# A change to a kernel

A Trainium2 kernel in Tile. Each change is traced through the code before it is run; then its result is given, and at the end why.

## The inputs

From the reference program:

~~~python
D_MODEL = 2048
BATCH = 1
SEQ = 128
DEPTH = 1
DEC_BATCH = 1
DEC_SEQ = 256
PAST_LEN = 128
GRID_W = 64
N_DIR = 2
A_W = D_MODEL // 2
B_W = D_MODEL - A_W
DK_A = 128
DV_A = 128
H_A = A_W // DV_A
DV_B = 256
DK_B = DV_B // 2
H_B = B_W // DV_B
CONV_W = 3
CHUNK = 64
FFN = 4 * D_MODEL
EPS = 1e-6
SPLIT_SIZES = (3 * A_W, A_W, N_DIR * H_A, N_DIR * H_A,
               H_B * DK_B, H_B * DK_B, B_W, B_W, N_DIR * H_B, N_DIR * H_B)
PROJ_W = sum(SPLIT_SIZES)
kernel_name = "hybrid_deltanet_mlstm_diffusion_step"
_drawn_inputs = setup_inputs
def setup_inputs(seed: int = 0) -> dict:
    key = jax.random.key(seed)
    ks = jax.random.split(key, 32)
    nrm = jax.random.normal
    d = D_MODEL
    dt = jnp.exp(jax.random.uniform(ks[17], (DEPTH, N_DIR, H_A), minval=np.log(1e-3), maxval=np.log(1e-1)))
    return {
        'x_prompt': nrm(ks[0], (BATCH, SEQ, d), jnp.float32),
        'x_sample': nrm(ks[1], (DEC_BATCH, DEC_SEQ, d), jnp.float32),
        'state_delta': 0.05 * nrm(ks[2], (DEC_BATCH, DEPTH, N_DIR, H_A, DK_A, DV_A), jnp.float32),
        'state_mlstm_C': 0.1 * nrm(ks[3], (DEC_BATCH, DEPTH, N_DIR, H_B, DK_B, DV_B), jnp.float32),
        'state_mlstm_n': 0.1 * nrm(ks[4], (DEC_BATCH, DEPTH, N_DIR, H_B, DK_B), jnp.float32),
        'state_mlstm_m': 0.5 * nrm(ks[5], (DEC_BATCH, DEPTH, N_DIR, H_B), jnp.float32),
        'c': nrm(ks[6], (DEC_BATCH, d), jnp.float32),
        'c_ctx': nrm(ks[7], (d,), jnp.float32),
        'w_ada': 0.5 * d ** -0.5 * nrm(ks[8], (DEPTH, d, 6 * d), jnp.float32),
        'b_ada': 0.01 * nrm(ks[9], (DEPTH, 6 * d), jnp.float32),
        'norm_mix_pre': 1.0 + 0.05 * nrm(ks[10], (DEPTH, d), jnp.float32),
        'norm_mix_post': 1.0 + 0.05 * nrm(ks[11], (DEPTH, d), jnp.float32),
        'norm_ffn_pre': 1.0 + 0.05 * nrm(ks[12], (DEPTH, d), jnp.float32),
        'norm_ffn_post': 1.0 + 0.05 * nrm(ks[13], (DEPTH, d), jnp.float32),
        'w_in': d ** -0.5 * nrm(ks[14], (DEPTH, d, PROJ_W), jnp.float32),
        'conv_w': CONV_W ** -0.5 * nrm(ks[15], (DEPTH, 3 * A_W, CONV_W), jnp.float32),
        'a_log': jnp.log(jax.random.uniform(ks[16], (DEPTH, N_DIR, H_A), minval=1.0, maxval=16.0)),
        'dt_bias': dt + jnp.log(-jnp.expm1(-dt)),
        'norm_a': 1.0 + 0.05 * nrm(ks[18], (DEPTH, DV_A), jnp.float32),
        'mlstm_ibias': -1.0 + 0.1 * nrm(ks[19], (DEPTH, N_DIR, H_B), jnp.float32),
        'mlstm_fbias': jax.random.uniform(ks[20], (DEPTH, N_DIR, H_B), minval=3.0, maxval=6.0),
        'norm_b': 1.0 + 0.05 * nrm(ks[21], (DEPTH, DV_B), jnp.float32),
        'w_out': d ** -0.5 * nrm(ks[22], (DEPTH, d, d), jnp.float32),
        'w_ffn1': d ** -0.5 * nrm(ks[23], (DEPTH, d, FFN), jnp.float32),
        'w_ffn2': FFN ** -0.5 * nrm(ks[24], (DEPTH, FFN, d), jnp.float32),
    }
def setup_inputs(seed=0):
    import zlib
    import numpy as np
    out = dict(_drawn_inputs(seed))
    spreads = {}
    factors = {'state_delta': 3.509,
     'state_mlstm_C': 8.0,
     'state_mlstm_n': 8.0,
     'state_mlstm_m': 8.0,
     'norm_mix_post': 3.918,
     'norm_ffn_pre': 3.9,
     'norm_ffn_post': 3.881,
     'norm_a': 5.056,
     'norm_b': 6.202}
    for name, (base, spread) in spreads.items():
        noise = np.random.default_rng([zlib.crc32(name.encode()), seed]).standard_normal(out[name].shape)
        drawn = base * np.exp(spread * noise) if base else spread * noise
        out[name] = __import__('jax').numpy.asarray(drawn.astype(out[name].dtype))
    for name, factor in factors.items():
        out[name] = (out[name] * factor).astype(out[name].dtype)
    return out
~~~

## The kernel

This version passes the check below. Parts that the changes do not touch are left out, as marked.

~~~python
import math
from contextlib import ExitStack
from types import SimpleNamespace
import numpy as np
import concourse.bacc as bacc
import concourse.bass as bass
import concourse.tile as tile
from concourse import mybir
from concourse.bass_utils import run_bass_kernel_spmd
from concourse.masks import make_identity
F32 = mybir.dt.float32
F32R = mybir.dt.float32r
BF16 = mybir.dt.bfloat16
ALU = mybir.AluOpType
AF = mybir.ActivationFunctionType
AX = mybir.AxisListType
PSUM = bass.MemoryType.PSUM
DRAM = bass.MemoryType.DRAM
P = 128
D = 2048
NK = D // P
NT = 3
TOK = NT * P
HA = 8
HB = 4
DVB = 256
FFN = 4 * D
EPS = 1e-6
NEG = -1e30
DKS = P ** -0.5
HP = 4000
ENG = {mybir.EngineType.PE, mybir.EngineType.DVE, mybir.EngineType.Activation}
DL, LL, VF, U0, U1 = 2, True, True, 6.0, 1.5
AH, NR, FQ = 1, 2, 'gpsimd'
T0, T1, T2, T3, T4, T5, T6 = 5.0, 2.0, 0.5, 0.5, 2.5, 1.8, 2.0
R1, R2, R3, ND2 = 1.5, 0.9, 0.3, 1
C_Q, C_K, C_V, C_AG = 0, 1024, 2048, 3072
C_GA = 4096
C_BQ, C_BK, C_BV, C_BO = 4128, 4640, 5152, 6176
C_GB = 7200
TSEL = ((0, 0, 128), (1, 128, 384))
def setup(S):
    nc, tc, A = S.nc, S.tc, S.A
    cp, tp = S.cp, S.tp
    c = S.c = SimpleNamespace()
    crow = tp.tile([32, P], F32, name="crow")
    nc.scalar.dma_start(crow[0:16], A.c_ctx.rearrange("(k p) -> k p", p=P))
    nc.scalar.dma_start(crow[16:32], A.c[0].rearrange("(k p) -> k p", p=P))
    S.xs = []
    for t in range(NT):
        x = S.p1.tile([P, D], F32, name=f"x{t}")
        nc.sync.dma_start(x, A.x_prompt[0] if t == 0 else A.x_sample[0, (t - 1) * P:t * P])
        S.xs.append(x)
    prow = tp.tile([P, P], F32, name="prow")
# ... lines 55 to 57 left out
    prow2 = tp.tile([32, P], F32, name="prow2")
    nc.scalar.dma_start(prow2[0:16], A.norm_mix_post[0].rearrange("(k p) -> k p", p=P))
    nc.scalar.dma_start(prow2[16:32], A.norm_ffn_post[0].rearrange("(k p) -> k p", p=P))
    c.ident = cp.tile([P, P], F32, name="ident")
    make_identity(nc, c.ident)
    c.ones = cp.tile([P, P], F32, name="ones")
    nc.vector.memset(c.ones, 1.0)
    zer = tp.tile([P, P], F32, name="zer")
    nc.vector.memset(zer, 0.0)
    c.tri, c.mneg = [], []
    for d in range(2):
        sgn = 1 if d == 0 else -1
        t = cp.tile([P, P], F32, name=f"tri{d}")
# ... lines 71 to 73 left out
        m = cp.tile([P, P], F32, name=f"mneg{d}")
# ... lines 75 to 77 left out
    c.nhalf = cp.tile([P, 1], F32, name="nhalf")
    nc.vector.memset(c.nhalf, -0.5)
    oh = tp.tile([P, 16], F32, name="oh")
    nc.vector.tensor_reduce(oh, c.ident.rearrange("p (j r) -> p r j", r=32)[:, 0:16, :], op=ALU.add, axis=AX.X)
    c.oh = cp.tile([P, 16], BF16, name="ohb")
    nc.vector.tensor_copy(c.oh, oh)
    ps = S.pm.tile([P, 512], F32, tag="m", name="ps_c")
    crs = tp.tile([32, P], F32, name="crs")
    nc.scalar.activation(crs, crow, AF.Silu)
    nc.tensor.transpose(ps[:, 0:32], crs, c.ident[0:32, 0:32])
    c.scz = cp.tile([P, NK, 32], F32, name="scz")
# ... lines 89 to 91 left out
    ps = S.pm.tile([P, 512], F32, tag="m", name="ps_p")
    nc.tensor.transpose(ps[:, 0:P], prow, c.ident)
    nc.tensor.transpose(ps[:, P:P + 32], prow2, c.ident[0:32, 0:32])
    c.pcol = cp.tile([P, P + 32], F32, name="pcol")
    nc.vector.tensor_copy(c.pcol, ps[:, 0:P + 32])
    c.scol = [cp.tile([P, NK, 2], F32, name=f"scol{i}") for i in range(2)]
    c.tcol = [cp.tile([P, NK, 2], F32, name=f"tcol{i}") for i in range(2)]
    c.gcol = [cp.tile([P, 2, NK], F32, name=f"gcol{i}") for i in range(2)]
def setup2(S):
    nc, A, c, cp = S.nc, S.A, S.c, S.cp
    c.cw = cp.tile([P, 24, 3], F32, name="cw")
    cwr = S.p1.tile([24, P, 3], F32, name="cwr")
    nc.scalar.dma_start(cwr, A.conv_w[0].rearrange("(b p) j -> b p j", p=P))
    ps = S.pm.tile([P, 512], F32, tag="m", name="ps_cw")
# ... lines 106 to 108 left out
    c.na = cp.tile([P, 1], F32, name="na")
    nc.scalar.dma_start(c.na, A.norm_a[0].rearrange("(p o) -> p o", o=1))
    c.nb = cp.tile([P, 2], F32, name="nb")
    nc.scalar.dma_start(c.nb, A.norm_b[0].rearrange("(b p) -> p b", p=P))
    c.alog = cp.tile([P, 16], F32, name="alog")
    nc.scalar.dma_start(c.alog, A.a_log[0].rearrange("d h -> (d h)").partition_broadcast(P))
    c.gbias = cp.tile([P, 32], F32, name="gbias")
    for i, ap in enumerate((A.dt_bias, A.mlstm_fbias, A.mlstm_ibias, A.state_mlstm_m)):
# ... lines 117 to 120 left out
        else:
            c.m0b = cp.tile([P, 8], F32, name="m0b")
            nc.scalar.dma_start(c.m0b, src.partition_broadcast(P))
    c.m0row = cp.tile([64, 1], F32, name="m0row")
# ... lines 125 to 127 left out
def ada_mod(S, sec, k0, m, pv):
# ... lines 129 to 135 left out
    tmp = S.wk.tile([P, m, 2], F32, tag="adatmp", name="adatmp")
    nc.vector.tensor_tensor(tmp, pv, bias, op=ALU.add)
# ... lines 138 to 143 left out
def ada_cols(S, ps, n):
    nc = S.nc
    row = S.wk.tile([P, 256], F32, tag="modrow", name="modrow", bufs=1)
    nc.scalar.copy(row[:, 0:n], ps[:, 0:n])
    if S.ahead:
        yield
    pt = S.pa.tile([P, 512], F32, tag="a", name="ps_col")
    for i in range(n // P):
        nc.tensor.transpose(pt[:, i * P:i * P + P], row[:, i * P:i * P + P], S.c.ident)
    t = S.wk.tile([P, 4, n // P, 2], F32, tag="modcol", name="modcol")
    nc.vector.tensor_copy(t, pt[:, 0:n].rearrange("p (i j r) -> p j i r", j=4, r=32)[:, :, :, 0:2])
    return t
def ada_steps(S, units, n):
# ... lines 157 to 160 left out
    ps = S.pa.tile([P, 512], F32, tag="a", name="ps_ada")
    def products(k, raw):
        for kk in range(kn):
            for u in range(nu):
                j = u * npar + (k + kk) % npar
                nc.tensor.matmul(ps[32 * j:32 * j + 32, 0:n], lhsT=c.scz[:, k + kk, :],
                                 rhs=raw[:, kk, u * n:u * n + n], start=k + kk < npar, stop=k + kk >= NK - npar)
    held = []
    for k in range(0, NK, kn):
        if S.fr:
            raw, eng = S.fr.tile([P, kn, nu * n], F32, tag="fr", name="raw_f", bufs=NR), getattr(nc, FQ)
        else:
            raw, eng = S.wp.tile([P, kn, nu * n], F32, tag="raw", name="raw_ada", bufs=S.nraw), nc.sync
# ... lines 174 to 189 left out
    for u, (sec, c0) in enumerate(units):
        s = S.wk.tile([P, m, 2], F32, tag="modsum", name="modsum")
        nc.vector.tensor_tensor(s, t[:, 2 * u], t[:, 2 * u + 1], op=ALU.add)
        ada_mod(S, sec, c0 // P, m, s)
def ada_vec(S, sec, c0):
# ... lines 195 to 197 left out
    acc = S.av.tile([P, 2, 512], F32, tag="adav", name="adav", bufs=1)
    for kt in range(NK):
        if kt % 2 == 0:
            raw = S.wp.tile([P, 2, 512], F32, tag="raw", name="raw_av", bufs=S.nraw)
# ... lines 202 to 212 left out
    ps = S.pa.tile([P, 512], F32, tag="a", name="ps_av")
# ... lines 214 to 217 left out
    pv = S.wk.tile([P, 4, 2], F32, tag="modsum4", name="modsum4")
    for h in range(2):
        nc.vector.tensor_copy(pv[:, 2 * h:2 * h + 2, :].rearrange("p i v -> p v i"), t[:, 2 * h:2 * h + 2, :, 0])
    ada_mod(S, sec, c0 // P, 4, pv)
def fill(S, n=None):
    if n is None:
        S.credit += S.rate
        n = int(S.credit)
        S.credit -= n
    while n > 0 and S.todo:
        try:
            next(S.todo[0])
            n -= 1
        except StopIteration:
            S.todo.pop(0)
            n -= 1
def push(S, split, products, i, kc):
    S.loads.append((split, lambda w: products(i, kc, w), []))
    advance(S, *S.depth)
def advance(S, nl, ns):
    while len(S.loads) > nl or len(S.splits) > ns:
        if len(S.loads) > nl:
            split, products, then = S.loads.pop(0)
            S.splits.append((split(), products, then))
        while len(S.splits) > ns:
            w, products, then = S.splits.pop(0)
            products(w)
            for f in then:
                f()
def after(S, f):
    if S.loads or S.splits:
        (S.loads or S.splits)[-1][2].append(f)
    else:
        f()
def chain(S, gen):
    S.chains.append([0.0, gen])
def weave(S, us):
    for q in (S.chains, S.side):
        left = us
        while q and left > 0:
            ch = q[0]
            ch[0] -= left
            left = 0.0
            while ch[0] <= 0:
                try:
                    ch[0] += next(ch[1])
                except StopIteration:
                    q.remove(ch)
                    left = -ch[0]
                    break
def finish(S, done=None):
    while (done not in S.done) if done else (S.chains or S.side):
        weave(S, 0.5)
def drain(S, left):
    while len(S.todo) > left:
        fill(S, 1)
def ada_later(S, sec, nvec=0):
    for i in range(2):
        if i < 2 - nvec:
            S.todo.append(ada_steps(S, [(sec, 1024 * i + 256 * u) for u in range(4)], 256))
        else:
            S.todo.extend(ada_vec(S, sec, 1024 * i + 512 * h) for h in range(2))
def gate_step(S, i):
    gate_rows(S, i)
    yield
def gate_rows(S, i):
    nc, c = S.nc, S.c
    ps = S.pa.tile([P, 512], F32, tag="a", name="ps_gr")
    nc.tensor.transpose(ps[0:32, 0:P], c.gcol[i].rearrange("p v k -> p (v k)"), c.ident)
    g = S.wk.tile([32, P], F32, tag="grow", name="grow", bufs=1)
    nc.vector.tensor_copy(g, ps[0:32, 0:P])
    nc.sync.dma_start(S.gpd[i].rearrange("v (k p) -> (v k) p", p=P), g)
def rstd_of(S, ss, n, inv, tag):
    nc = S.nc
    v = S.wk.tile([P, n], F32, tag=tag + "v", name=tag + "v")
    nc.vector.tensor_scalar(v, ss, inv, EPS, op0=ALU.mult, op1=ALU.add)
    r = S.wk.tile([P, n], F32, tag=tag + "r", name=tag + "r")
    nc.gpsimd.tensor_tensor(r, v, S.c.nhalf.to_broadcast([P, n]), op=ALU.pow)
    return r
def build_hT(S, xs, kt, which, diag=None):
    nc, c = S.nc, S.c
    ps = S.pm.tile([P, 512], F32, tag="m", name="ps_hT")
# ... lines 300 to 305 left out
    h = S.wk.tile([P, TOK], F32, tag="hfull", name="hfull")
# ... lines 307 to 312 left out
def diag_of(S, r, t):
    d = S.wk.tile([P, P], F32, tag="diag", name="diag", bufs=3)
    S.nc.vector.tensor_scalar(d, S.c.ident, r, None, op0=ALU.mult)
    return d
def alloc_act(S):
    hh = [[S.hp.tile([P, 8, TOK], F32R, tag=f"h{a}{b}", name=f"h{a}{b}") for b in range(2)] for a in range(2)]
    return lambda kt: (hh[kt // 8][0][:, kt % 8, :], hh[kt // 8][1][:, kt % 8, :])
def wchunk(S, srcs, kn):
    nc = S.nc
    n = sum(ap.shape[1] for ap in srcs)
    raw = S.wp.tile([P, kn, n], F32, tag="raw", name="raw", bufs=S.nraw)
    o = 0
    for ap in srcs:
        m = ap.shape[1]
        nc.sync.dma_start(raw[:, :, o:o + m], ap.rearrange("(k p) n -> p k n", p=P))
        o += m
    return lambda: wsplit(S, raw, kn, n)
def wsplit(S, raw, kn, n):
    nc = S.nc
    hi = S.wp.tile([P, kn, n], F32R, tag="whi", name="whi")
    nc.scalar.copy(hi, raw)
    lo = S.wp.tile([P, kn, n], F32R, tag="wlo", name="wlo")
    nc.vector.tensor_tensor(lo, raw, hi.bitcast(F32), op=ALU.subtract)
    return hi, lo
def gemm(S, fm, wsrc, kcs, act, evac, psum=None, kn=2, between=None):
    nc = S.nc
    psum = psum or (lambda s: S.pg.tile([P, 512], F32, tag="g", name="ps_g"))
    ps = [None] * 4
    def products(i, kc, hi, lo):
        ns = hi.shape[2] // P if fm else NT
        last = i == len(kcs) - 1
        sk = [(s, kk) for s in range(ns) for kk in range(kn)]
        if last or not S.lolate:
            order = [(s, kk, p) for s, kk in sk for p in range(3)]
        else:
            order = [(s, kk, p) for s, kk in sk for p in range(2)] + [(s, kk, 2) for s, kk in sk]
        for s, kk, p in order:
            if ps[s] is None:
                ps[s] = psum(s)
            w = slice(s * P, s * P + P)
            a, b = act(kn * kc + kk)[p == 0], (hi, lo)[p == 2]
            st, sp = (i, kk, p) == (0, 0, 0), last and (kk, p) == (kn - 1, 2)
            if fm:
                nc.tensor.matmul(ps[s][:, 0:TOK], lhsT=b[:, kk, w], rhs=a, start=st, stop=sp)
            else:
                nc.tensor.matmul(ps[s], lhsT=a[:, w], rhs=b[:, kk, :], start=st, stop=sp)
            if sp:
                evac(s, ps[s])
            weave(S, (TOK if fm else 512) / 2400)
        fill(S)
    for i, kc in enumerate(kcs):
        if between:
            between(i)
        push(S, wchunk(S, wsrc(kc), kn), lambda i, kc, w: products(i, kc, *w), i, kc)
def wcols(w, c0, n=512, kn=2):
    return lambda kc: [w[kc * kn * P:(kc + 1) * kn * P, c0:c0 + n]]
def phase1(S):
    nc, tc, A, c = S.nc, S.tc, S.A, S.c
    S.hT = alloc_act(S)
    S.bqk = [S.mp.tile([P, 2, TOK], F32, tag=f"bqk{h}", name=f"bqk{h}") for h in range(HB)]
    S.vaug = [S.mp.tile([P, HB, DVB + 1], F32, tag=f"vaug{t}", name=f"vaug{t}") for t in range(NT)]
    p1 = S.p1
    xs = S.xs
    ss = p1.tile([P, NT], F32, name="ssx")
    for t in range(NT):
        junk = p1.tile([P, D], F32, tag="junk", name="junk", bufs=1)
# ... lines 379 to 381 left out
    bo = [[p1.tile([P, 512], F32, name=f"bo{n}{t}") for t in range(NT)] for n in range(2)]
    gT = p1.tile([P, TOK], F32, name="gT")
    w_in = A.w_in[0]
    pieces = [(0, 1), (1, 1)] + [(k, 2) for k in range(2, NK, 2)]
    NP = len(pieces)
    S.todo = [ada_steps(S, [(0, P * k), (1, P * k)], P * kn) for k, kn in pieces]
    S.rate = 2.0
    for p, (k0, kn) in enumerate(pieces):
# ... lines 390 to 392 left out
        else:
            drain(S, NP - 1 - p)
        def acc(dst, src):
            if p == 0:
                nc.scalar.copy(dst, src)
            else:
                nc.vector.tensor_tensor(dst, src, dst, op=ALU.add)
# ... lines 400 to 406 left out
        ps = S.pm.tile([P, 512], F32, tag="m", name="ps_gates")
# ... lines 408 to 425 left out
        def bo_evac(s, ps, n):
            acc(bo[n][s], ps)
            if p == NP - 1:
                nc.scalar.activation(bo[n][s], bo[n][s], AF.Sigmoid)
                nc.sync.dma_start(S.gbd[s][:, n * 512:n * 512 + 512], bo[n][s])
# ... lines 431 to 433 left out
GW = 96
def setup3(S, p1):
    nc, A = S.nc, S.A
    w = p1.tile([P, NK, GW], F32, name="wg")
    nc.gpsimd.memset(w, 0.0)
    nc.scalar.dma_start(w[:, :, 0:32], A.w_in[0, :, C_GA:C_GA + 32].rearrange("(k p) n -> p k n", p=P))
    nc.scalar.dma_start(w[:, :, 32:48], A.w_in[0, :, C_GB:C_GB + 16].rearrange("(k p) n -> p k n", p=P))
    hi = p1.tile([P, NK, GW], F32R, name="wgh")
    nc.scalar.copy(hi, w)
    lo = p1.tile([P, NK, GW], F32R, name="wgl")
    nc.vector.tensor_tensor(lo, w, hi.bitcast(F32), op=ALU.subtract)
    return hi, lo
def gates_cols(S, gT):
    nc = S.nc
    ps = S.pm.tile([P, 512], F32, tag="m", name="ps_gc")
    for t in range(NT):
        nc.tensor.transpose(ps[:, 48 * t:48 * t + 48], gT[0:48, t * P:(t + 1) * P], S.c.ident[0:48, 0:48])
    gt = S.ga.tile([P, NT, 48], F32, name="gt")
    nc.vector.tensor_copy(gt, ps[:, 0:144].rearrange("p (t n) -> p t n", t=NT))
    return gt
def rows3(S, nat, n, name):
    nc = S.nc
    pad = S.ga.tile([P, NT, 80], F32, name=name + "p")
    nc.vector.memset(pad, 0.0)
    rest = nat
    for i in range(3):
        b = S.ga.tile([P, NT, n], BF16, tag="r3b", name="r3b")
        nc.vector.tensor_copy(b, rest)
        nc.vector.tensor_copy(pad[:, :, 32 * i:32 * i + n], b)
        if i < 2:
            nxt = S.ga.tile([P, NT, n], F32, tag="r3r", name="r3r", bufs=2)
            nc.vector.tensor_tensor(nxt, rest, pad[:, :, 32 * i:32 * i + n], op=ALU.subtract)
            rest = nxt
    ps = S.pm.tile([P, 512], F32, tag="m", name="ps_r3")
# ... lines 468 to 470 left out
def spread(S, ps, rows, r):
    S.nc.tensor.matmul(ps, lhsT=S.c.oh[0:80, r:r + 1].to_broadcast([80, P]), rhs=rows, start=True, stop=True)
def gates(S, gt):
    nc, c, gp = S.nc, S.c, S.gp
    G = S.G = SimpleNamespace()
    T = lambda n, name: gp.tile([P, NT, n], F32, name=name)
    X = lambda n, name: S.ga.tile([P, NT, n], F32, name=name)
# ... lines 478 to 488 left out
    ea = S.ga.tile([P, 16], F32, name="gea")
# ... lines 490 to 508 left out
    ps = S.pm.tile([P, 512], F32, tag="m", name="ps_cum")
# ... lines 510 to 524 left out
    B = X(8, "bcum")
# ... lines 526 to 532 left out
    G.gcr = gp.tile([80, TOK], BF16, name="gcr")
    nc.vector.tensor_copy(G.gcr, rows3(S, G.gc, 16, "gcr"))
    G.apad = S.ga.tile([P, NT, 64], F32, name="apad")
# ... lines 536 to 539 left out
    ps = S.pm.tile([P, 512], F32, tag="m", name="ps_arow")
    for t in range(NT):
        nc.tensor.matmul(ps[0:64, t * P:(t + 1) * P], lhsT=G.apad[:, t, :], rhs=c.ident, start=True, stop=True)
    arow = S.ga.tile([64, TOK], F32, name="arow")
    nc.vector.tensor_copy(arow, ps[0:64, 0:TOK])
    mrow = S.ga.tile([64, TOK], F32, name="mrow")
# ... lines 546 to 555 left out
    ps = S.pm.tile([P, 512], F32, tag="m", name="ps_mcol")
# ... lines 557 to 564 left out
    G.nmr = S.ga.tile([80, TOK], BF16, name="nmr")
    nc.vector.tensor_copy(G.nmr, rows3(S, nM, 8, "nmr"))
    mtp = S.ga.tile([P, 8], F32, name="mtp")
# ... lines 568 to 574 left out
def mlstm_head(S, h):
    nc, c, G, wk = S.nc, S.c, S.G, S.ml
    qT, kT = S.bqk[h][:, 0, :], S.bqk[h][:, 1, :]
    cn = wk.tile([P, 2, DVB + 1], F32, tag="cn", name="cn")
# ... lines 579 to 581 left out
    qk = wk.tile([P, 5, P], F32, tag="qk", name="qk")
    p0 = S.pm.tile([P, 512], F32, tag="m", name="ps_qk0")
# ... lines 584 to 586 left out
    kn = wk.tile([P, P], F32, tag="kn", name="kn")
    nc.vector.tensor_copy(kn, p0[:, P:2 * P])
    p1 = S.pm.tile([P, 512], F32, tag="m", name="ps_qk1")
# ... lines 590 to 594 left out
    def weights(d):
        col = 32 * d + h
        dh = 4 * d + h
        pb = S.pm.tile([P, 512], F32, tag="m", name="ps_nm")
        spread(S, pb[:, 0:TOK], G.nmr, dh)
        E = wk.tile([P, 4, P], F32, tag="E", name="E")
# ... lines 601 to 607 left out
        eM = wk.tile([P, 2, P], F32, tag="eM", name="eM")
        nc.scalar.activation(eM, pb[:, P:TOK].rearrange("p (a b) -> p a b", a=2), AF.Exp, bias=c.m0b[:, dh:dh + 1])
        last = P - 1 if d == 0 else 0
        ksc = wk.tile([P, 1], F32, tag="ksc", name="ksc")
# ... lines 612 to 618 left out
        qs = wk.tile([P, 2, P], F32, tag="qs", name="qs")
        nc.vector.scalar_tensor_tensor(qs, in0=qT[:, P:TOK].rearrange("p (a b) -> p a b", a=2), scalar=DKS, in1=eM,
                                       op0=ALU.mult, op1=ALU.mult)
        ks = wk.tile([P, P], F32, tag="ks", name="ks")
        nc.vector.tensor_scalar(ks, kn, ksc, None, op0=ALU.mult)
        return E, eM, qs, ks, i, j, dh
    def apply(d, E, eM, qs, ks, i, j, dh):
        pc = S.pm.tile([P, 512], F32, tag="m", name="ps_cn")
        nc.tensor.matmul(pc[:, 0:DVB + 1], lhsT=ks, rhs=S.vaug[0][:, h, :], start=True, stop=True)
        cf = wk.tile([P, DVB + 1], F32, tag="cf", name="cf")
# ... lines 629 to 631 left out
        for it in range(NT):
            pn = S.pm.tile([P, 512], F32, tag="m", name="ps_num")
# ... lines 634 to 642 left out
            den = wk.tile([P, 1], F32, tag="den", name="den", bufs=3)
# ... lines 644 to 659 left out
    ss = wk.tile([P, NT], F32, tag="mss", name="mss")
    for t in range(NT):
        junk = wk.tile([P, DVB], F32, tag="mjunk", name="mjunk")
        nc.scalar.activation(junk, hs[t], AF.Square, accum_out=ss[:, t:t + 1])
    r = rstd_of(S, ss, NT, 1.0 / DVB, "rm")
    gb = wk.tile([P, NT, DVB], F32, tag="gb", name="gb")
    for t in range(NT):
        nc.sync.dma_start(gb[:, t, :], S.gbd[t][:, h * DVB:(h + 1) * DVB])
        nc.vector.scalar_tensor_tensor(hs[t], in0=hs[t], scalar=r[:, t:t + 1], in1=gb[:, t, :],
                                       op0=ALU.mult, op1=ALU.mult)
def split_T(S, tiles, ncol, dst):
    nc, c = S.nc, S.c
    ps = S.pm.tile([P, 512], F32, tag="m", name="ps_yT")
    for t in range(NT):
        nc.tensor.transpose(ps[:, t * P:(t + 1) * P], tiles[t], c.ident)
    hi, lo = dst
    nc.scalar.activation(hi, ps[:, 0:TOK], AF.Copy, scale=ncol)
    nc.vector.scalar_tensor_tensor(lo, in0=ps[:, 0:TOK], scalar=ncol, in1=hi.bitcast(F32),
                                   op0=ALU.mult, op1=ALU.subtract)
def conv_silu(S, ps, blk, dst):
    nc, c = S.nc, S.c
    w = lambda j: c.cw[:, blk, j:j + 1]
    tmp = S.de.tile([P, TOK], F32, tag="cv", name="cv", bufs=2)
    nc.scalar.activation(tmp, ps[:, 0:TOK], AF.Copy, scale=w(1))
    pv = ps[:, 0:TOK].rearrange("p (s n) -> p s n", n=64)
    tv = tmp.rearrange("p (s n) -> p s n", n=64)
    nc.vector.scalar_tensor_tensor(tv[:, :, 1:64], in0=pv[:, :, 0:63], scalar=w(0), in1=tv[:, :, 1:64],
                                   op0=ALU.mult, op1=ALU.add)
    nc.vector.scalar_tensor_tensor(tv[:, :, 0:63], in0=pv[:, :, 1:64], scalar=w(2), in1=tv[:, :, 0:63],
                                   op0=ALU.mult, op1=ALU.add)
    nc.vector.scalar_tensor_tensor(tmp[:, 64:65], in0=ps[:, 63:64], scalar=w(0), in1=tmp[:, 64:65],
                                   op0=ALU.mult, op1=ALU.add)
    nc.vector.scalar_tensor_tensor(tmp[:, 63:64], in0=ps[:, 64:65], scalar=w(2), in1=tmp[:, 63:64],
                                   op0=ALU.mult, op1=ALU.add)
    nc.scalar.activation(dst, tmp, AF.Silu)
def delta_static(S):
    nc, dl = S.nc, S.dl
    S.Tm = [dl.tile([P, 6, P], F32, name=f"Tm{d}", bufs=1) for d in range(2)]
    S.Nc = dl.tile([P, 6, 64], F32, name="Nc", bufs=1)
    S.tA = dl.tile([P, 13, 32], F32, name="tA", bufs=1)
    S.X = dl.tile([NI, 32, 32], F32, name="X", bufs=1)
    for t in S.Tm + [S.Nc, S.tA]:
        nc.gpsimd.memset(t, 0.0)
NI = 52
DMA_SCRATCH = 1024
LAY = 32 * 13 * 4 * 32 + 32 * 13 * 32
def lay_rows(d):
    a = d[0:P * 13 * 32]
    return bass.AP(a.tensor, a.offset, [[13 * 32, P], [32 * 32, 13], [1, 32]])
def lay_items(d):
    a = d[0:NI * 1024]
    return bass.AP(a.tensor, a.offset, [[32 * 32, NI], [13 * 32, 32], [1, 32]])
def delta_qk(S, Q, q):
    w_in = S.A.w_in[0]
    def evac(s, ps):
        if s == 0:
            if q > 1:
                finish(S, f"rest{q - 2}")
            Q.sqk = S.de.tile([P, 4, TOK], F32, tag="slq", name="slq", bufs=2)
        conv_silu(S, ps, 8 * (s // 2) + 2 * q + s % 2, Q.sqk[:, s, :])
    gemm(S, True, lambda kp: [w_in[kp * 256:(kp + 1) * 256, o + 256 * q:o + 256 * q + 256] for o in (C_Q, C_K)],
         range(8), S.hT, evac)
def delta_v(S, Q, q):
    def evac(s, ps):
        if s == 0:
            Q.sv = S.de.tile([P, 2, TOK], F32, tag="slv", name="slv", bufs=2)
        conv_silu(S, ps, 16 + 2 * q + s, Q.sv[:, s, :])
    gemm(S, True, wcols(S.A.w_in[0], C_V + 256 * q, 256, 4), range(4), S.hT, evac, kn=4)
def delta_first(S, Q, q):
    Q.qT = [Q.sqk[:, h, :] for h in range(2)]
    Q.kT = [Q.sqk[:, 2 + h, :] for h in range(2)]
    Q.col = lambda g, d, t, h: g[:, t, 8 * d + 2 * q + h:8 * d + 2 * q + h + 1]
    Q.pt = lambda nm: S.pm.tile([P, 512], F32, tag="m", name=nm)
    yield T0
    yield from delta_prep(S, Q, q, Q.sqk)
    S.side.append([0.0, delta_sub(S, Q, q)])
def delta_rest(S, Q, q):
    while f"sub{q}" not in S.done:
        yield 0.2
    yield from delta_levels(S, Q)
    yield from delta_scan(S, Q, q)
    delta_norm(S, q)
    S.done.add(f"rest{q}")
def delta_prep(S, Q, q, sqk):
    nc, c, G, dl = S.nc, S.c, S.G, S.dl
    qT, kT, col, pt = Q.qT, Q.kT, Q.col, Q.pt
    ps = pt("ps_ss")
    for i in range(4):
        sq = S.de.tile([P, TOK], F32, tag="cv", name="sq", bufs=2)
        nc.scalar.activation(sq, sqk[:, i, :], AF.Square)
        yield T3
        for t in range(NT):
            nc.tensor.matmul(ps[:, 3 * i + t:3 * i + t + 1], lhsT=sq[:, t * P:(t + 1) * P], rhs=c.ones[:, 0:1],
                             start=True, stop=True)
    ss = dl.tile([P, 12], F32, tag="ss", name="ss")
    nc.vector.tensor_scalar(ss, ps[:, 0:12], EPS, None, op0=ALU.add)
    pw = dl.tile([P, 12], F32, tag="pw", name="pw")
    nc.gpsimd.tensor_tensor(pw, ss, c.nhalf.to_broadcast([P, 12]), op=ALU.pow)
    nc.vector.tensor_scalar(S.rq[:, 2 * q:2 * q + 2, :], pw[:, 0:6].rearrange("p (h t) -> p h t", h=2), DKS, None,
                            op0=ALU.mult)
    nk = dl.tile([P, 6], F32, tag="nk", name="nk")
    nc.vector.tensor_tensor(nk, ss[:, 6:12], pw[:, 6:12], op=ALU.mult)
    nc.vector.tensor_tensor(pw[:, 6:12], pw[:, 6:12], pw[:, 6:12], op=ALU.mult)
    w = dl.tile([P, 2, 2, NT], F32, tag="w", name="w")
    wn = dl.tile([P, 2, 2, NT], F32, tag="wn", name="wn")
    for d in range(2):
        bv = G.beta[:, :, 8 * d + 2 * q:8 * d + 2 * q + 2].rearrange("p t h -> p h t")
        nc.vector.tensor_tensor(w[:, d], bv, pw[:, 6:12].rearrange("p (h t) -> p h t", h=2), op=ALU.mult)
    nc.vector.tensor_scalar(wn, w, -1.0, None, op0=ALU.mult)
    Am = [dl.tile([P, 6, P], F32, tag=f"Am{d}", name=f"Am{d}", bufs=2) for d in range(2)]
    at = [[None, None] for _ in range(2)]
    qe = [[None, None] for _ in range(2)]
    for h in range(2):
        pG, pP = pt("ps_G"), pt("ps_P")
        for t in range(NT):
            tt = slice(t * P, (t + 1) * P)
            nc.tensor.matmul(pG[:, tt], lhsT=kT[h][:, tt], rhs=kT[h][:, tt], start=True, stop=True)
            nc.tensor.matmul(pP[:, tt], lhsT=kT[h][:, tt], rhs=qT[h][:, tt], start=True, stop=True)
        for d in range(2):
            pb = pt("ps_bc")
            spread(S, pb[:, 0:TOK], G.gcr, 8 * d + 2 * q + h)
            DT = dl.tile([P, NT, P], F32, tag="DT", name="DT", bufs=2)
            for t in range(NT):
                nc.vector.scalar_tensor_tensor(DT[:, t, :], in0=pb[:, t * P:(t + 1) * P], scalar=col(G.gc, d, t, h),
                                               in1=c.mneg[d], op0=ALU.subtract, op1=ALU.min)
            nc.scalar.activation(DT, DT, AF.Exp)
            eg = dl.tile([P, 2 * P], F32, tag="eg", name="eg", bufs=1)
            nc.scalar.activation(eg, pb[:, P:TOK], AF.Exp)
            for t in range(NT):
                nc.vector.scalar_tensor_tensor(Am[d][:, 3 * h + t, :], in0=pG[:, t * P:(t + 1) * P],
                                               scalar=wn[:, d, h, t:t + 1], in1=DT[:, t, :], op0=ALU.mult, op1=ALU.mult)
            at[h][d] = S.da.tile([P, NT, P], F32, tag="at", name="at", bufs=8)
            nc.vector.tensor_tensor(at[h][d], pP[:, 0:TOK].rearrange("p (t n) -> p t n", t=NT), DT, op=ALU.mult)
            qe[h][d] = dl.tile([P, 2 * P], F32, tag="qe", name="qe", bufs=8)
            nc.vector.tensor_tensor(qe[h][d], qT[h][:, P:TOK], eg, op=ALU.mult)
            yield T4
    Q.w, Q.Am, Q.at, Q.qe, Q.nk = w, Am, at, qe, nk
def delta_sub(S, Q, q):
    nc, dl, Am = S.nc, S.dl, Q.Am
    dA, dX = [S.dr.tile([LAY], F32, tag=f"dA{i}", name=f"dA{i}") for i in range(2)]
    tA, X = S.tA, S.X
    for b in range(4):
        bb = slice(32 * b, 32 * b + 32)
        nc.vector.transpose(tA[bb, 0:6, :], Am[0][bb, :, bb])
        nc.scalar.copy(tA[bb, 6:12, :], Am[1][bb, :, bb])
    nc.sync.dma_start(lay_rows(dA), tA)
    nc.sync.dma_start(X, lay_items(dA))
    yield U0
    tmp = dl.tile([NI, 256], F32, tag="Xt", name="Xt", bufs=1)
    for j in range(1, 31):
        n = 31 - j
        tv = tmp[:, 0:n * j].rearrange("p (a b) -> p a b", b=j)
        nc.vector.tensor_tensor(tv, X[:, j + 1:32, j:j + 1].to_broadcast([NI, n, j]),
                                X[:, j:j + 1, 0:j].to_broadcast([NI, n, j]), op=ALU.mult)
        nc.vector.tensor_tensor(X[:, j + 1:32, 0:j], X[:, j + 1:32, 0:j], tv, op=ALU.add)
        if j % 2 == 0:
            yield U1
    nc.vector.memset(X.rearrange("p a b -> p (a b)")[:, 0:1024:33], 1.0)
    nc.sync.dma_start(lay_items(dX), X)
    Q.Nx = S.dl.tile([P, 13, 32], F32, tag="Nx", name="Nx", bufs=1)
    nc.sync.dma_start(Q.Nx, lay_rows(dX))
    yield U0
    S.done.add(f"sub{q}")
def delta_levels(S, Q):
    nc, dl, Am, pt, Nx = S.nc, S.dl, Q.Am, Q.pt, Q.Nx
    Tm, Nc = S.Tm, S.Nc
    Nd = [Nx[:, 0:6, :], dl.tile([P, 6, 32], F32, tag="Nd1", name="Nd1", bufs=1)]
    for b in range(4):
        bb = slice(32 * b, 32 * b + 32)
        nc.vector.transpose(Tm[0][bb, :, bb], Nd[0][bb])
        nc.vector.transpose(Nd[1][bb], Nx[bb, 6:12, :])
        nc.scalar.copy(Tm[1][bb, :, bb], Nx[bb, 6:12, :])
        nc.vector.tensor_copy(Nc[bb, :, 32 * (b % 2):32 * (b % 2) + 32], Nd[b // 2][bb])
    sl = lambda o, n=32: slice(o, o + n)
    v6 = lambda ps, n: ps[:, 0:6 * n].rearrange("p (u c) -> p u c", u=6)
    pw_ = pt("ps_w32")
    W = v6(pw_, 32)
    for u in range(6):
        for p in range(2):
            lo, hi = sl(64 * p), sl(64 * p + 32)
            nc.tensor.matmul(W[hi, u, :], lhsT=Am[0][lo, u, hi], rhs=Nd[0][lo, u, :], start=True, stop=True)
            nc.tensor.matmul(W[lo, u, :], lhsT=Am[1][hi, u, lo], rhs=Nd[1][hi, u, :], start=True, stop=True)
    Ws = dl.tile([P, 6, 32], F32, tag="Ws", name="Ws", bufs=1)
    nc.vector.tensor_copy(Ws, W)
    yield T5
    pT, pN = pt("ps_t32"), pt("ps_n32")
    T32, N32 = v6(pT, 32), v6(pN, 32)
    for u in range(6):
        for p in range(2):
            lo, hi = sl(64 * p), sl(64 * p + 32)
            nc.tensor.matmul(T32[lo, u, :], lhsT=Ws[hi, u, :], rhs=Tm[0][hi, u, hi], start=True, stop=True)
            nc.tensor.matmul(T32[hi, u, :], lhsT=Ws[lo, u, :], rhs=Tm[1][lo, u, lo], start=True, stop=True)
        a, b = sl(32), sl(64)
        nc.tensor.matmul(N32[a, u, :], lhsT=Tm[0][a, u, a], rhs=Ws[a, u, :], start=True, stop=True)
        nc.tensor.matmul(N32[b, u, :], lhsT=Tm[1][b, u, b], rhs=Ws[b, u, :], start=True, stop=True)
    for p in range(2):
        lo, hi = sl(64 * p), sl(64 * p + 32)
        nc.vector.tensor_copy(Tm[0][lo, :, hi], T32[lo])
        nc.scalar.copy(Tm[1][hi, :, lo], T32[hi])
    nc.vector.tensor_copy(Nc[sl(32), :, 0:32], N32[sl(32)])
    nc.scalar.copy(Nc[sl(64), :, 32:64], N32[sl(64)])
    yield T5
    lo, hi = sl(0, 64), sl(64, 64)
    W = v6(pt("ps_w64"), 64)
    for u in range(6):
        nc.tensor.matmul(W[hi, u, :], lhsT=Am[0][lo, u, hi], rhs=Nc[lo, u, :], start=True, stop=True)
        nc.tensor.matmul(W[lo, u, :], lhsT=Am[1][hi, u, lo], rhs=Nc[hi, u, :], start=True, stop=True)
    W64 = dl.tile([P, 6, 64], F32, tag="DT", name="W64", bufs=2)
    nc.vector.tensor_copy(W64, W)
    yield T5
    T = v6(pt("ps_t64"), 64)
    for u in range(6):
        nc.tensor.matmul(T[lo, u, :], lhsT=W64[hi, u, :], rhs=Tm[0][hi, u, hi], start=True, stop=True)
        nc.tensor.matmul(T[hi, u, :], lhsT=W64[lo, u, :], rhs=Tm[1][lo, u, lo], start=True, stop=True)
    nc.vector.tensor_copy(Tm[0][lo, :, hi], T[lo])
    nc.scalar.copy(Tm[1][hi, :, lo], T[hi])
    yield T5
def delta_scan(S, Q, q):
    nc, c, G = S.nc, S.c, S.G
    kT, col, pt, w, at, qe, nk, sv = Q.kT, Q.col, Q.pt, Q.w, Q.at, Q.qe, Q.nk, Q.sv
    chains = [(d, h) for d in range(2) for h in range(2)]
    vn, kd, S0 = [], {}, {}
    for h in range(2):
# ... lines 883 to 887 left out
        v = S.da.tile([P, NT, P], F32, tag="vn", name="vn", bufs=2)
# ... lines 889 to 891 left out
        for d in range(2):
            for t in (0, 1 + d):
                kd[d, h, t] = S.da.tile([P, P], F32, tag="kd", name="kd", bufs=8)
                nc.scalar.activation(kd[d, h, t], pk[:, t * P:(t + 1) * P], AF.Copy, scale=col(G.kdf, d, t, h))
            S0[d, h] = S.da.tile([P, P], F32, tag="S0", name="S0", bufs=4)
# ... lines 897 to 899 left out
    for step in range(3):
# ... lines 901 to 905 left out
        else:
# ... lines 907 to 913 left out
            for i, (d, h) in enumerate(chains):
                t = tof(d)
                r[d, h] = S.da.tile([P, P], F32, tag="r", name="r", bufs=4)
# ... lines 917 to 923 left out
        for i, (d, h) in enumerate(chains):
            t = tof(d)
            v = vv[d, h, t] = S.da.tile([P, P], F32, tag="vv", name="vv", bufs=12)
# ... lines 927 to 931 left out
        if step < 2:
# ... lines 933 to 936 left out
            for i, (d, h) in enumerate(chains):
                t = tof(d)
                Sn = S.da.tile([P, P], F32, tag="Sn", name="Sn", bufs=4)
# ... lines 940 to 947 left out
    for h in range(2):
# ... lines 949 to 960 left out
        for t in range(NT):
            junk = S.da.tile([P, P], F32, tag="r", name="ojunk", bufs=4)
            nc.scalar.activation(junk, pv[:, t, :], AF.Square, accum_out=S.ssA[:, hh, t:t + 1])
        yield T2
def delta_norm(S, q):
    nc = S.nc
    rv = S.rq[:, 2 * q:2 * q + 2, :]
    f = S.da.tile([P, 2, NT], F32, tag="f", name="f")
    nc.vector.tensor_tensor(f, rv, rv, op=ALU.mult)
    nc.vector.tensor_tensor(f, f, S.ssA[:, 2 * q:2 * q + 2, :], op=ALU.mult)
    r = rstd_of(S, f.rearrange("p h t -> p (h t)"), 6, 1.0 / P, "rd")
    nc.vector.tensor_tensor(S.fA[:, 2 * q:2 * q + 2, :], r.rearrange("p (h t) -> p h t", h=2), rv, op=ALU.mult)
def ag_block(S, n, at4=None):
    nc, c = S.nc, S.c
    ga = []
    def evac(s, ps):
        if s == 0:
            finish(S, f"rest{n + 1}")
            ga.append(S.de.tile([P, NT, 512], F32, tag="slq", name="ga", bufs=2))
        nc.scalar.activation(ga[0][:, s, :], ps, AF.Silu)
    gemm(S, False, wcols(S.A.w_in[0], C_AG + 512 * n), range(8), S.hT, evac, between=at4)
    return ga
def yA_finish(S, n, ga):
    nc, c = S.nc, S.c
    ga = ga[0]
    for i in range(4):
        h = 4 * n + i
        hs = slice(h * P, (h + 1) * P)
        for t in range(NT):
            nc.vector.scalar_tensor_tensor(S.yA[:, t, hs], in0=S.yA[:, t, hs], scalar=S.fA[:, h, t:t + 1],
                                           in1=ga[:, t, i * P:(i + 1) * P], op0=ALU.mult, op1=ALU.mult)
        split_T(S, [S.yA[:, t, hs] for t in range(NT)], c.na, S.yT(h))
def mid(S):
    nc, tc, A, c = S.nc, S.tc, S.A, S.c
    S.x1 = [S.fp.tile([P, D], F32, name=f"x1_{t}") for t in range(NT)]
    mp = S.fp
    drain(S, 9 + ND2)
    gp1 = [mp.tile([P, D], F32, tag=("ah", "al")[v], name=f"gp1_{v}", bufs=2) for v in range(2)]
    xr = [mp.tile([P, D], F32, tag=f"y2_{t}", name=f"xr{t}") for t in range(NT)]
    ss = mp.tile([P, NT, 4], F32, name="ssm")
    def evac(s, ps, n):
        cs = slice(n * 512, n * 512 + 512)
        junk = mp.tile([P, 512], F32, tag="fj", name="midj", bufs=2)
        nc.scalar.activation(junk, ps, AF.Square, accum_out=ss[:, s, n:n + 1])
        nc.vector.tensor_tensor(S.x1[s][:, cs], ps, gp1[min(s, 1)][:, cs], op=ALU.mult)
    def load(n, i):
        if i in (4, 5):
            cs = slice(n * 512, n * 512 + 512)
            nc.sync.dma_start(gp1[i - 4][:, cs], S.gpd[0][i - 4][cs].partition_broadcast(P))
        if n > 0 and i == 6:
            t = n - 1
            nc.sync.dma_start(xr[t], A.x_prompt[0] if t == 0 else A.x_sample[0, (t - 1) * P:t * P])
# ... lines 1013 to 1018 left out
    S.hT = alloc_act(S)
    ss2 = mp.tile([P, NT, 2], F32, name="ss2")
    diag, r2 = [], []
    for t in range(NT):
        s1 = S.wk.tile([P, 1], F32, tag="s1", name="s1")
# ... lines 1024 to 1031 left out
    for t in range(NT):
        s2 = S.wk.tile([P, 1], F32, tag="s1", name="s2")
# ... lines 1034 to 1042 left out
def ffn(S):
    nc, tc, A, c = S.nc, S.tc, S.A, S.c
    fp = S.fp
    y2 = [fp.tile([P, D], F32, tag=f"y2_{t}", name=f"y2_{t}") for t in range(NT)]
    w1, w2 = A.w_ffn1[0], A.w_ffn2[0]
    NC = FFN // 1024
    psum_dn = lambda s: S.pm.tile([P, 512], F32, tag="m", name="ps_dn")
    act = {}
    gp2 = []
    def up(ch):
        hi = fp.tile([P, 8, TOK], F32R, tag="ah", name="ah", bufs=2)
        lo = fp.tile([P, 8, TOK], F32R, tag="al", name="al", bufs=2)
        def evac(s, ps, b):
            i = 4 * b + s
            rl = fp.tile([P, TOK], F32, tag="rl", name="rl", bufs=3)
            nc.scalar.activation(rl, ps[:, 0:TOK], AF.Relu)
            nc.scalar.activation(hi[:, i, :], rl, AF.Square)
            nc.gpsimd.tensor_tensor(rl, rl, rl, op=ALU.mult)
            nc.vector.tensor_tensor(lo[:, i, :], rl, hi[:, i, :].bitcast(F32), op=ALU.subtract)
# ... lines 1062 to 1064 left out
    ss = fp.tile([P, NT, 4], F32, name="ssf")
    def down(ch):
        def evac(s, ps, n):
            dst = y2[s][:, n * 512:n * 512 + 512]
            if ch == 0:
                nc.scalar.copy(dst, ps)
            else:
                nc.vector.tensor_tensor(dst, ps, dst, op=ALU.add)
            if ch == NC - 1:
                junk = fp.tile([P, 512], F32, tag="fj", name="fj", bufs=2)
                nc.scalar.activation(junk, dst, AF.Square, accum_out=ss[:, s, n:n + 1])
                eng = nc.vector if n == 3 else nc.gpsimd
                eng.tensor_tensor(dst, dst, gp2[min(s, 1)][:, n * 512:n * 512 + 512], op=ALU.mult)
# ... lines 1078 to 1081 left out
    for ch in range(NC):
        if ch + 1 < NC:
            up(ch + 1)
        if ch == NC - 1:
            for v in range(2):
                g = fp.tile([P, D], F32, tag=("ah", "al")[v], name=f"gp2_{v}", bufs=2)
# ... lines 1088 to 1091 left out
def final(S, y2, ss):
    nc, A, c = S.nc, S.A, S.c
    for t in range(NT):
        s1 = S.wk.tile([P, 1], F32, tag="s1", name="s1f")
        nc.vector.tensor_reduce(s1, ss[:, t, :], op=ALU.add, axis=AX.X)
        r = rstd_of(S, s1, 1, 1.0 / D, "r1")
        dst = S.O.yp[0] if t == 0 else S.O.ys[0, (t - 1) * P:t * P]
        for k in range(2):
            cs = slice(k * 1024, (k + 1) * 1024)
            nc.vector.scalar_tensor_tensor(y2[t][:, cs], in0=y2[t][:, cs], scalar=r, in1=S.x1[t][:, cs],
                                           op0=ALU.mult, op1=ALU.add)
            nc.sync.dma_start(dst[:, cs], y2[t][:, cs])
def body(tc, A, O):
    with ExitStack() as ctx:
        nc = tc.nc
        S = SimpleNamespace(nc=nc, tc=tc, A=A, O=O, todo=[], chains=[], done=set(), credit=0.0, rate=1.7, nraw=4, ahead=0, fr=None, av=None, loads=[], splits=[], depth=(0, 0), lolate=False, side=[])
        ent = ctx.enter_context
        sub = lambda st, nm, bufs=1: st.enter_context(tc.tile_pool(name=nm, bufs=bufs, reuse_waits="tile"))
        S.cp = ent(tc.tile_pool(name="cp", bufs=1))
        S.hp = ent(tc.tile_pool(name="hp", bufs=1))
        S.wp = ent(tc.tile_pool(name="wp", bufs=2))
        S.wk = ent(tc.tile_pool(name="wk", bufs=2))
        S.dr = ent(tc.tile_pool(name="dr", bufs=2, space=DRAM))
        S.drp = ent(tc.tile_pool(name="drp", bufs=1, space=DRAM))
        S.pg = ent(tc.tile_pool(name="pg", bufs=4, space=PSUM))
        S.pm = ent(tc.tile_pool(name="pm", bufs=3, space=PSUM))
        S.pa = ent(tc.tile_pool(name="pa", bufs=1, space=PSUM))
        S.gpd = [S.drp.tile([2, D], F32, name=f"gpd{i}") for i in range(2)]
        S.gbd = [S.drp.tile([P, 1024], F32, name=f"gbd{t}") for t in range(NT)]
        with ExitStack() as mx:
            S.gp = sub(mx, "gp")
            S.yB = [S.gp.tile([P, 1024], F32, name=f"yB{t}") for t in range(NT)]
            S.rq, S.ssA, S.fA = [S.gp.tile([P, 8, NT], F32, name=n) for n in ("rq", "ssA", "fA")]
            with ExitStack() as ms:
                S.mp = sub(ms, "mp")
                S.ga = sub(ms, "ga")
                with tc.tile_pool(name="p1", bufs=1, reuse_waits="tile") as S.p1:
                    with tc.tile_pool(name="tp", bufs=1, reuse_waits="tile") as S.tp:
# ... lines 1130 to 1132 left out
                S.fr = mx.enter_context(tc.tile_pool(name="fr", bufs=2, side="right", reuse_waits="tile"))
                S.de = mx.enter_context(tc.tile_pool(name="de", bufs=2, side="right", reuse_waits="tile"))
                ada_later(S, 2)
                S.todo.append(gate_step(S, 0))
                ada_later(S, 3)
                ada_later(S, 4, ND2)
                ada_later(S, 5, 2)
                S.todo.append(gate_step(S, 1))
                S.rate = R1
                S.ahead = AH
                mx.enter_context(tc.manual_schedule(engines=ENG))
                S.depth, S.lolate = (DL, 1), LL
                for h in range(HB):
                    chain(S, mlstm_head(S, h))
                Q = [SimpleNamespace() for _ in range(4)]
                delta_qk(S, Q[0], 0)
                if VF:
                    delta_v(S, Q[0], 0)
                finish(S)
            S.da = sub(mx, "da", 2)
            S.dl = sub(mx, "dl", 2)
            S.yA = S.da.tile([P, NT, 1024], F32, name="yA", bufs=1)
            delta_static(S)
            def go(q):
                chain(S, delta_first(S, Q[q], q))
                if q > 0:
                    chain(S, delta_rest(S, Q[q - 1], q - 1))
                if q == 3:
                    chain(S, delta_rest(S, Q[3], 3))
            for q in range(4):
                if q > 0:
                    delta_qk(S, Q[q], q)
                after(S, lambda: go(q)) if 0 else after(S, lambda q=q: go(q))
                if q > 0 or not VF:
                    delta_v(S, Q[q], q)
            g0 = ag_block(S, 0)
            g1 = ag_block(S, 1)
            advance(S, 0, 0)
            finish(S)
            S.depth, S.lolate = (0, 0), False
            yy = [[S.hp.tile([P, 8, TOK], F32R, tag=f"h{a}{b}", name=f"y{a}{b}") for b in range(2)] for a in range(2)]
            S.yT = lambda kt: [yy[1 - kt // 8][b][:, kt % 8, :] for b in range(2)]
            for k in range(8):
                split_T(S, [S.yB[t][:, k * P:(k + 1) * P] for t in range(NT)], S.c.nb[:, k % 2:k % 2 + 1], S.yT(8 + k))
            yA_finish(S, 0, g0)
            yA_finish(S, 1, g1)
        S.fp = ent(tc.tile_pool(name="fp", bufs=1, reuse_waits="tile"))
        S.av = S.fp
        S.rate = R2
        S.ahead, S.fr = 0, None
        mid(S)
        S.rate = R3
        y2, ss = ffn(S)
        final(S, y2, ss)
NAMES = ("x_prompt", "x_sample", "state_delta", "state_mlstm_C", "state_mlstm_n", "state_mlstm_m", "c", "c_ctx",
         "w_ada", "b_ada", "norm_mix_pre", "norm_mix_post", "norm_ffn_pre", "norm_ffn_post", "w_in", "conv_w",
         "a_log", "dt_bias", "norm_a", "mlstm_ibias", "mlstm_fbias", "norm_b", "w_out", "w_ffn1", "w_ffn2")
OUTS = (("yp", (1, P, D)), ("ys", (1, 2 * P, D)), ("delta", (1, 1, 2, HA, P, P)), ("C", (1, 1, 2, HB, P, DVB)),
        ("n", (1, 1, 2, HB, P)), ("m", (1, 1, 2, HB)))
def kernel(**inputs):
    nc = bacc.Bacc("TRN2", target_bir_lowering=False, num_devices=1, dynamic_dma_scratch_size=DMA_SCRATCH)
    arrays = {n: np.ascontiguousarray(inputs[n]) for n in NAMES}
    A = SimpleNamespace(**{n: nc.dram_tensor(n, arrays[n].shape, F32, kind="ExternalInput").ap() for n in NAMES})
    O = SimpleNamespace(**{n: nc.dram_tensor("out_" + n, s, F32, kind="ExternalOutput").ap() for n, s in OUTS})
    with tile.TileContext(nc) as tc:
        body(tc, A, O)
    nc.finalize()
    res = run_bass_kernel_spmd(nc, [arrays], core_ids=[0])
    return tuple(res.results[0]["out_" + n] for n, _ in OUTS)
~~~

## The check

Each version is built for the chip and then run in the instruction-level simulator with its race detector on. The run must end, and the outputs must be finite and agree with the reference within bounds. A version can fail by a data race, a semaphore race, a deadlock, NaN or inf, wrong values, a read of memory that it has not written, or a refusal by the build. The simulator fills memory that was never written with NaN and refuses most reads of bytes that still belong to an earlier tile. Tile gives a tile its slot at its first write; tiles of one tag take their slots in the order in which the code first writes them, while other ready work may be reordered; a deadlock over slots is found when the kernel is built.

## Change 1, to the kernel above

~~~diff
--- before.py
+++ after.py
@@ -30,7 +30,7 @@
 DKS = P ** -0.5
 HP = 4000
 ENG = {mybir.EngineType.PE, mybir.EngineType.DVE, mybir.EngineType.Activation}
-DL, LL, VF, U0, U1 = 2, True, True, 6.0, 1.5
+DL, LL, VF, U0, U1, U2, V0, F0 = 2, True, True, 6.0, 2.0, 3.0, 2.0, 2.56
 AH, NR, FQ = 1, 2, 'gpsimd'
 T0, T1, T2, T3, T4, T5, T6 = 5.0, 2.0, 0.5, 0.5, 2.5, 1.8, 2.0
 R1, R2, R3, ND2 = 1.5, 0.9, 0.3, 1
@@ -249,9 +249,25 @@
         (S.loads or S.splits)[-1][2].append(f)
     else:
         f()
+def later(S, us, f):
+    if S.pace:
+        S.timers.append([us, f])
+    else:
+        f()
+def run_timers(S, left=99):
+    while S.timers and (len(S.timers) > left or S.timers[0][0] <= 0):
+        S.timers.pop(0)[1]()
 def chain(S, gen):
     S.chains.append([0.0, gen])
 def weave(S, us):
+    for t in S.timers:
+        t[0] -= us
+    run_timers(S)
+    if S.pace:
+        S.due -= us
+        while S.due <= 0 and S.todo:
+            S.due += S.pace
+            fill(S, 1)
     for q in (S.chains, S.side):
         left = us
         while q and left > 0:
@@ -359,7 +375,8 @@
             if sp:
                 evac(s, ps[s])
             weave(S, (TOK if fm else 512) / 2400)
-        fill(S)
+        if not S.pace:
+            fill(S)
     for i, kc in enumerate(kcs):
         if between:
             between(i)
@@ -679,6 +696,7 @@
 def conv_silu(S, ps, blk, dst):
     nc, c = S.nc, S.c
     w = lambda j: c.cw[:, blk, j:j + 1]
+    run_timers(S, left=1)
     tmp = S.de.tile([P, TOK], F32, tag="cv", name="cv", bufs=2)
     nc.scalar.activation(tmp, ps[:, 0:TOK], AF.Copy, scale=w(1))
     pv = ps[:, 0:TOK].rearrange("p (s n) -> p s n", n=64)
@@ -691,7 +709,7 @@
                                    op0=ALU.mult, op1=ALU.add)
     nc.vector.scalar_tensor_tensor(tmp[:, 63:64], in0=ps[:, 64:65], scalar=w(2), in1=tmp[:, 63:64],
                                    op0=ALU.mult, op1=ALU.add)
-    nc.scalar.activation(dst, tmp, AF.Silu)
+    later(S, V0, lambda: nc.scalar.activation(dst, tmp, AF.Silu))
 def delta_static(S):
     nc, dl = S.nc, S.dl
     S.Tm = [dl.tile([P, 6, P], F32, name=f"Tm{d}", bufs=1) for d in range(2)]
@@ -731,6 +749,7 @@
     Q.col = lambda g, d, t, h: g[:, t, 8 * d + 2 * q + h:8 * d + 2 * q + h + 1]
     Q.pt = lambda nm: S.pm.tile([P, 512], F32, tag="m", name=nm)
     yield T0
+    run_timers(S, left=0)
     yield from delta_prep(S, Q, q, Q.sqk)
     S.side.append([0.0, delta_sub(S, Q, q)])
 def delta_rest(S, Q, q):
@@ -802,8 +821,10 @@
         bb = slice(32 * b, 32 * b + 32)
         nc.vector.transpose(tA[bb, 0:6, :], Am[0][bb, :, bb])
         nc.scalar.copy(tA[bb, 6:12, :], Am[1][bb, :, bb])
-    nc.sync.dma_start(lay_rows(dA), tA)
-    nc.sync.dma_start(X, lay_items(dA))
+    yield 1.0
+    nc.scalar.dma_start(lay_rows(dA), tA)
+    yield U2
+    nc.scalar.dma_start(X, lay_items(dA))
     yield U0
     tmp = dl.tile([NI, 256], F32, tag="Xt", name="Xt", bufs=1)
     for j in range(1, 31):
@@ -815,9 +836,11 @@
         if j % 2 == 0:
             yield U1
     nc.vector.memset(X.rearrange("p a b -> p (a b)")[:, 0:1024:33], 1.0)
-    nc.sync.dma_start(lay_items(dX), X)
+    yield U1
+    nc.scalar.dma_start(lay_items(dX), X)
     Q.Nx = S.dl.tile([P, 13, 32], F32, tag="Nx", name="Nx", bufs=1)
-    nc.sync.dma_start(Q.Nx, lay_rows(dX))
+    yield U2
+    nc.scalar.dma_start(Q.Nx, lay_rows(dX))
     yield U0
     S.done.add(f"sub{q}")
 def delta_levels(S, Q):
@@ -975,7 +998,7 @@
     ga = []
     def evac(s, ps):
         if s == 0:
-            finish(S, f"rest{n + 1}")
+            finish(S, f"rest{n + 2}")
             ga.append(S.de.tile([P, NT, 512], F32, tag="slq", name="ga", bufs=2))
         nc.scalar.activation(ga[0][:, s, :], ps, AF.Silu)
     gemm(S, False, wcols(S.A.w_in[0], C_AG + 512 * n), range(8), S.hT, evac, between=at4)
@@ -1104,7 +1127,7 @@
 def body(tc, A, O):
     with ExitStack() as ctx:
         nc = tc.nc
-        S = SimpleNamespace(nc=nc, tc=tc, A=A, O=O, todo=[], chains=[], done=set(), credit=0.0, rate=1.7, nraw=4, ahead=0, fr=None, av=None, loads=[], splits=[], depth=(0, 0), lolate=False, side=[])
+        S = SimpleNamespace(nc=nc, tc=tc, A=A, O=O, todo=[], chains=[], done=set(), credit=0.0, rate=1.7, nraw=4, ahead=0, fr=None, av=None, loads=[], splits=[], depth=(0, 0), pace=0.0, due=0.0, timers=[], lolate=False, side=[])
         ent = ctx.enter_context
         sub = lambda st, nm, bufs=1: st.enter_context(tc.tile_pool(name=nm, bufs=bufs, reuse_waits="tile"))
         S.cp = ent(tc.tile_pool(name="cp", bufs=1))
@@ -1141,7 +1164,7 @@
                 S.rate = R1
                 S.ahead = AH
                 mx.enter_context(tc.manual_schedule(engines=ENG))
-                S.depth, S.lolate = (DL, 1), LL
+                S.depth, S.lolate, S.pace = (DL, 1), LL, F0
                 for h in range(HB):
                     chain(S, mlstm_head(S, h))
                 Q = [SimpleNamespace() for _ in range(4)]
@@ -1169,7 +1192,7 @@
             g1 = ag_block(S, 1)
             advance(S, 0, 0)
             finish(S)
-            S.depth, S.lolate = (0, 0), False
+            S.depth, S.lolate, S.pace = (0, 0), False, 0.0
             yy = [[S.hp.tile([P, 8, TOK], F32R, tag=f"h{a}{b}", name=f"y{a}{b}") for b in range(2)] for a in range(2)]
             S.yT = lambda kt: [yy[1 - kt // 8][b][:, kt % 8, :] for b in range(2)]
             for k in range(8):
~~~

### Trace

1. The diff in order.
   - Constants: `U1` goes 1.5 to 2.0; `U2=3.0`, `V0=2.0`, `F0=2.56` are new.
   - `later` and `run_timers` are new. `weave` now ages timers and, when `S.pace` is set, runs `fill(S, 1)`.
   - `gemm` skips its own `fill` when pacing.
   - `conv_silu` calls `run_timers(S, left=1)` and defers its last Silu (tag `cv`, bufs 2; dst in `slq` or `slv`).
   - `delta_first` flushes timers before `delta_prep`.
   - `delta_sub` moves four DMAs (`dA`, `X`, `dX`, `Nx`) from sync to scalar, with added yields.
   - `ag_block` waits for `rest{n+2}` instead of `rest{n+1}`.
   - `body` initialises the new fields, sets `pace`, and clears it.

2. Tag `cv` against the deferred Silu. In delta_qk one `s` takes 2*3 products of 0.16 us in the last call, so evacs are 0.96 us apart and V0 is 2.0. At s=0, tmp0 is written and its timer queued. At s=1, one timer stays and tmp1 is written. At s=2 two timers wait; `left=1` pops tmp0's, its Silu is issued, and tmp2 can take that slot. At s=3 the same happens for tmp1. At most one older tmp has an unissued reader when a new one is written, which two slots hold. The closures bind `tmp` and `dst` per call, so no late binding.

3. Could `sq` in delta_prep, also tag `cv`, hold a slot across its `yield T3` while tmp timers are pending? Sequence to fear: sq written, tmp1 written, sq replaced, tmp2 written with tmp1's Silu unissued. ACT is in manual order, so that might deadlock. The time of prep decides it. `go(q)` runs after the last product of qk(q) (for q=0, of v(0)). The first weave starts the generator, and it yields 5.0. The sq phase is then about 5 to 7 us after go. In delta_v a call is 2*4*3=24 products, 3.84 us; four calls are 15.4 us; the first evac comes at about 13.4 us. For q=0 the following gemm is qk(1), whose first evac is at about 27.8 us. No conv_silu falls in the window if the chain starts at once.

4. Does it start at once? `weave` only serves `q[0]`, so an older rest would delay first(q). For q=0 `finish(S)` emptied the list of mlstm chains. For q=1 first(0) ends at about 5+2+10=17 us, well before go(1) at 30.7. For q=2 and 3, `finish(S, f"rest{q - 2}")` in the s=0 evac of qk(q) completes the last queued chain before go(q). The start is immediate every time, and the fear of step 3 is closed.

5. Does any reader get ahead of a deferred Silu? `sqk` is first read in delta_prep, after `run_timers(S, left=0)`. `sv` is read in delta_scan by rest(q). For q=0..2 that follows first(q+1). For q=3, rest3 also waits for sub3, which takes 1+3+6+15*2+2+3+6 = 51 us; v(3)'s last timer is due 2 us after its evac. Written first in all cases.

6. DMAs on the ACT queue. ACT is in `ENG`, so a DMA waiting for a slot now blocks the ACT instructions behind it. `Nx` has bufs=1: the DMA of Nx(q) needs Nx(q-1) released, and delta_levels(q-1) holds `nc.scalar.copy` readers. Is that always traced earlier? Side generators run one after another, so sub(q) starts only when sub(q-1) is done. Its Nx load comes 45 us later. rest(q-1) polls every 0.2 us and reaches levels at once if it is at the head.
   - q=1: go(1) at 30.7, first(1) ends near 48, sub0 ends near 17+51=68; levels(0) about 68, Nx(1) about 113.
   - q=2: sub1 ends about 119; rest1 has waited since about 115. Nx(2) about 164.
   - q=3: first(3) ends about 166, sub2 about 170, Nx(3) about 215.
   Forced finishes advance both lists by the same 0.5. Levels is always ahead of the next load, with wide margin.

7. The other three. After the `memset` of `tA` in `delta_static`, `tA` and `X` are single tiles written and read only by successive subs; the store of tA precedes the next sub's writes in order, and the X load precedes the DVE loop. DRAM round trips dA to X and dX to Nx: the Trainium skill's DMA page says the same queue does not order a read after a write; a completion wait does. The DRAM tiles are pool tiles, so Tile makes those waits by tracking accesses. A wait on ACT for a DMA already issued cannot form a cycle. The page also makes ACT a legal HWDGE issuer; dtypes are equal, so no cast.

8. `slq` in ag_block. Allocation order is Q0, Q1, Q2, Q3, ga0, ga1 over two slots, so ga0 takes Q2's and ga1 takes Q3's. Readers of Q2's kT end in rest2, of Q3's in rest3. `rest{n+2}` names exactly those. Both chains exist: go(3) runs with qk(3)'s last product, before any ag evac. The endless loop that a missing name would give does not arise.

9. Fills inside weave. They touch `pa` (one bank), `fr`, `wk`; other users of tag `a` are all in the todo list, which stays serial. They fall between matmuls of open `g` groups, but in another bank, so by the skill's PSUM rules no `first_mm` reaches those bits. Evac and finish are outside weave, so no generator is re-entered.

10. Fill count. 64 product calls at 3.84 us are 245.8 us; over 2.56 that is 96, the same as 64*1.5 before. The finish loops add more. Could they reach `ada_vec` while `S.av` is None? Six items precede it: five ada_steps and a gate. The loop and yields of ada_steps, and lines 195 to 197 of ada_vec, are left out, so neither the count nor a guard is visible. This remains open and carries no verdict.

11. Weighing. Nothing printed leads to a fault. The riskiest new access is the scalar-queue load of `Nx` in front of ACT readers of the old one; serial side generators with 45 us between close it. The `cv` sharing is next, closed by `left=1` and the `finish` in delta_qk. The residual risk is the hidden ada_vec start. The forecast is a pass.

Verdict before the run: it passes the check (chance of passing: 77 in 100).

### Result

The version passed the check.

## Why change 1 passed

A near version deadlocked:

~~~text
DeadlockException: Deadlock detected!
Tile ga_7782 (needed by I-7783, InstActivation from kernel.py::1003) is waiting for a slot of tag 'slq' of pool 'de' (bufs=2); all of that tag's slots are held by ga_7412, slq_6512.
Tile whi_8213 (needed by I-8214, InstTensorCopy from kernel.py::349) is waiting for a slot of tag 'whi' (without tag= or offset=, a tile's tag is its name) of pool 'wp' (bufs=2); all of that tag's slots are held by whi_8155, whi_8182.
Tile ps_k_7851 (needed by I-7853, InstMatmult from kernel.py::910) is waiting for a slot of tag 'm' of pool 'pm' (bufs=3); all of that tag's slots are held by ps_k_7829, ps_t64_7813, ps_v_7850.
[cut]
~~~

From that version to this one:

~~~diff
--- before.py
+++ after.py
@@ -999,5 +999,5 @@
     def evac(s, ps):
         if s == 0:
-            finish(S, f"rest{n + 1}")
+            finish(S, f"rest{n + 2}")
             ga.append(S.de.tile([P, NT, 512], F32, tag="slq", name="ga", bufs=2))
         nc.scalar.activation(ga[0][:, s, :], ps, AF.Silu)
~~~

The tightest place is `slq`, two slots, six tiles in order: four `Q.sqk`, then two `ga`. The second `ga` needs the slot of `Q[3].sqk`, whose kT is used until `rest3`. `finish(S, f"rest{n + 2}")` makes the code emit all of `rest3` before that Silu, so no reader stands behind it.

The near version waited only for `rest2`. Its message shows `ga_7782` waiting while `ga_7412` and `slq_6512` hold the slots. ACT keeps program order under `manual_schedule`, so later ACT instructions stand behind that Silu. `ps_k_7851` waits for an `m` slot held by, among others, `ps_k_7829`; likely the kd activations that free it are behind the Silu, and the kT readers behind the PE wait. The scan lines are left out.

The old kernel also had `rest{n + 1}`. There a sub chain took 6 + 15*1.5 + 6 = 34.5 us of weave time, against 51 now, so the last kT readers in `rest3` were likely emitted before the second `ga`. The rule comes from the code and the message: a slot's old readers must not stand behind its new writer in an in-order engine stream, nor depend on work that stands behind it there.

On a chip. No chip run of this version is shown, and a pass in the simulator leaves that open.

The trace in hindsight. The forecast was right. Step 8 decided it: it gave the allocation order, matched the second `ga` to Q3's slot and found that `rest{n+2}` names the last readers; it rests on the left-out kT reads in `delta_scan`. Step 11 ranked the `Nx` load above this place, though the near version broke at `slq`. Recounted: 51 us per sub chain, 64 calls of 3.84 us, 96 fills, six items before the first `ada_vec`. Step 5 rests on unseen reads of `sv`. Step 10's doubt about `ada_vec` with `S.av` None rested on left-out lines; the pass settles it for this build.

To carry over. When yields or pacing delay generator chains in a manually ordered kernel, recheck every `finish` that guards a reused tag: it should wait, by name or with a bare `finish(S)`, until the chain holding the last readers of the slot being taken has emitted them, rather than rely on that chain having run early.
